# A change to a kernel

A Trainium2 kernel in raw Bass. Each change is traced through the code before it is run; then its result is given, and at the end why.

## The inputs

From the reference program:

~~~python
D_MODEL = 1024
BATCH = 1
SEQ = 256
DEPTH = 2
HEAD_DIM = 128
N_MEM_TOK = 256
MEM_HEADS = 4
MEM_W = MEM_HEADS * HEAD_DIM
A_GROUPS = ((128, 1), (512, 4), (2048, 16))
N_A_GROUPS = len(A_GROUPS)
A_HEADS = 8
A_W = A_HEADS * HEAD_DIM
B_Q_HEADS = 8
B_KV_HEADS = 2
B_GROUP = B_Q_HEADS // B_KV_HEADS
B_W = B_Q_HEADS * HEAD_DIM
B_KV_W = B_KV_HEADS * HEAD_DIM
MIX_W = A_W
BRANCH_W = MIX_W + MEM_W
IN_A = 3 * N_A_GROUPS * A_W + MEM_W + BRANCH_W
IN_B = B_W + 2 * B_KV_W + MEM_W + BRANCH_W
ROPE_THETA = 500000.0
ROT_DIM_A = HEAD_DIM // 4
AXIAL_THETA = 10000.0
GRID_W = 64
Q_BLOCK = 128
EPS = 1e-6
N_A = (DEPTH + 1) // 2
N_B = DEPTH // 2
HEAD_DIM_2 = 64
ROPE_THETA_2 = 10000.0
A_KV_HEADS = 2
A_WINDOW = 128
B_HEADS = 4
IDX_HEADS = 4
IDX_DIM = 64
IDX_TOPK_MAX = 256
IDX_W_SCALE = (IDX_HEADS * IDX_DIM) ** -0.5
C_HEADS = 4
C_NOPE = 64
C_ROPE = 32
C_V = 64
C_Q_RANK = 256
C_KV_RANK = 128
A_Q = A_HEADS * HEAD_DIM_2
A_KV = A_KV_HEADS * HEAD_DIM_2
B_KV = HEAD_DIM_2
def setup_inputs(seed=0):
    out = dict(first_inputs(seed))
    for name, value in second_inputs(seed + 1).items():
        if name != "x":
            out[name + "_2"] = value
    return out
def setup_inputs(seed=0):
    import zlib
    import numpy as np
    out = dict(_drawn_inputs(seed))
    spreads = {}
    factors = {'norm_g': 3.528,
     'mem_norm_g': 8.0,
     'mem_qn_g': 8.0,
     'mem_kn_g': 7.062,
     'qn_a': 8.0,
     'kn_a': 8.0,
     'qn_b': 8.0,
     'kn_b': 8.0,
     'attn_sinks_2': 22.945,
     'c_q_norm_g_2': 8.0,
     'c_kv_norm_g_2': 8.0}
    for name, (base, spread) in spreads.items():
        noise = np.random.default_rng([zlib.crc32(name.encode()), seed]).standard_normal(out[name].shape)
        drawn = base * np.exp(spread * noise) if base else spread * noise
        out[name] = __import__('jax').numpy.asarray(drawn.astype(out[name].dtype))
    for name, factor in factors.items():
        out[name] = (out[name] * factor).astype(out[name].dtype)
    return out
~~~

## The kernel

This version passes the check below. Parts that the changes do not touch are left out, as marked.

~~~python
TOK, D, P = 256, 1024, 128
BIG = 1e30
MARK = -3e38
def constants():
    import numpy as np
    f = np.float32
    parts, cols, at = ([], []), {}, [0, 0]
    def put(name, a, n=0):
        a = np.ascontiguousarray(a, dtype=f).reshape(P, -1)
        cols[name] = (at[n], at[n] + a.shape[1])
        at[n] += a.shape[1]
        parts[n].append(a)
# ... lines 13 to 18 left out
    at[1] = keep = at[0]
# ... lines 20 to 50 left out
class Lane:
    def __init__(self, e, sem, done, counted):
        self.e, self.sem, self.done, self.counted = e, sem, done, counted
        self.n, self.passed, self.q, self.cut, self.stop = 0, {}, 0, 0, 0
    def wait_ge(self, *points):
        for point in points:
            if point is not None and self.passed.get(id(point[0]), 0) < point[1]:
                self.passed[id(point[0])] = point[1]
                self.e.wait_ge(*point)
    def did(self, *event):
        self.n += 1
        if event and not self.counted:
            self.done[event] = (self.sem, self.n)
        return self.sem, 1
    def last(self):
        return (self.sem, self.n) if self.n else None
    def follow(self):
        self.wait_ge(self.last())
        return self.e
# ... lines 70 to 77 left out
class BankOf(dict):
    def __init__(self, first):
        self.first = first
    def __missing__(self, event):
        return self.first
class Bank:
    def __init__(self, t):
        self.t, self.free = t, None
def program(nc, t, out, cols, keep):
# ... lines 87 to 93 left out
    MUL, ADD, SUB, MAX = ALU.mult, ALU.add, ALU.subtract, ALU.max
    COPY, EXP, LN, SQUARE = ACT.Copy, ACT.Exp, ACT.Ln, ACT.Square
# ... lines 96 to 109 left out
    def bc(ap, shape):
        return ap.to_broadcast(shape)
# ... lines 112 to 116 left out
    ident = K("ident")
    rows = sb("rows", P, 1568)
    gcol = sb("gcol", P, 48)
    X = sb("X", P, 2, D)
# ... lines 121 to 124 left out
    qT = sb("qT", P, 4, TOK)
    kT = sb("kT", P, 4, TOK)
    S = sb("S", P, 2, 4, TOK)
    PT = sb("PT", P, 2, 2, 4, P)
    Y = sb("Y", P, 2, 1536)
# ... lines 130 to 133 left out
    H2 = arena[:, :].rearrange("p (t c) -> p t c", t=2)
# ... lines 135 to 150 left out
    maskR = sb("maskR", P, 2, TOK, dt=F32R)
# ... lines 152 to 168 left out
    QC, KVC, KF = qkv[0]
    cT = mKT
    yT2 = [sb("yT2H", P, 8, TOK, at=("hTL", 0), dt=F32R), sb("yT2L", P, 8, TOK, at=("T0", 0), dt=F32R)]
    qL = [Y[:, n, 1024:1536].rearrange("p (j n) -> p j n", j=2) for n in range(2)]
    kL = [kT[:, 1:3, :], sb("kL1", P, 2, TOK, at=("qkv1", 9216))]
    maskC = sb("maskC", P, 2, TOK, at=("qkv1", 4096), dt=F32R)
    ALPHA = float((2 * 2) ** 0.25)
    SC = float(P) ** -0.5
    free6 = qkv_set[1][:, :, :, :].rearrange("p a b c -> p (a b c)").rearrange("p (s a n) -> p s a n", s=6, a=2)
    W = free6[:, 1, :, :]
# ... lines 179 to 182 left out
    SG = sb("SG", P, 2, 16)
    gT = sb("gT", 16, TOK)
    GB = free6[:, 2, :, :]
    hid = [sb(f"hid{n}", P, 2, TOK, at=("S", 2048 * n), dt=F32R) for n in range(4)]
# ... lines 187 to 191 left out
    OH = sb("OH", P, 2, 512, at=("qT", 0), dt=F32R)
# ... lines 193 to 196 left out
    def small(n, *name):
        if name not in small_of:
            if small_at[0] + n > 512:
                small_at[0] = 0
            small_of[name] = small_at[0]
            small_at[0] += n
        a = small_of[name]
        return sm[:, a:a + n]
# ... lines 205 to 215 left out
    def R(name):
        a, b = row_at[name]
        return rows[:, a:b]
    def over_rows(ap, n):
        return ap.rearrange("l n -> (l n)").unsqueeze(0).to_broadcast([P, n])
# ... lines 221 to 225 left out
    def slab(name, width, pieces):
        slab_at[name], slab_w[name] = 2 * len(halves), width
        halves.extend(pieces)
    def cols_slab(name, w, a, b):
        v = w[:, a:b].rearrange("(k p) n -> p k n", p=P)
        slab(name, b - a, [(lambda r: r[:, 0:4 * (b - a)].rearrange("p (k n) -> p k n", k=4), [v[:, 4 * h:4 * h + 4, :]]) for h in range(2)])
# ... lines 232 to 237 stand in the diff
    def down_slab(name, e, l):
        v = t["w_down_2"][l, e].rearrange("(k p) n -> p k n", p=P)
        slab(name, 1024, [(lambda r: r[:, :].rearrange("p (k n) -> p k n", k=2), [v])])
    wa, wb = t["w_in_a"][0], t["w_in_b"][0]
    cols_slab("mk0", t["w_mem_kv"][0], 0, 512)
    cols_slab("mv0", t["w_mem_kv"][0], 512, 1024)
    for u, (hb, g) in enumerate(UN):
# ... lines 245 to 251 left out
    for n in OUT_ORDER:
        slab(f"o0{n}", 1024, by_rows(t["w_out"][0], 4 * n))
# ... lines 254 to 259 left out
    for n in OUT_ORDER_1:
        cols_slab(f"g1{n}", wb, 2048 + 512 * n, 2560 + 512 * n)
    for n in OUT_ORDER_1:
        slab(f"o1{n}", 1024, by_rows(t["w_out"][1], 4 * n))
# ... lines 264 to 272 stand in the diff
                down_slab(f"dn{l}{e - 1}", e - 1, l)
        down_slab(f"dn{l}15", 15, l)
    def start(name):
        return slab_at[name]
# ... lines 277 to 282 left out
    for h, (_, srcs) in enumerate(halves):
# ... lines 284 to 299 left out
    w_high, w_low, w_used = sem("w_high"), sem("w_low"), sem("w_used")
# ... lines 301 to 307 left out
    done, bank_of, counted = {}, BankOf(banks[0]), []
    def at(*event):
        return done[event] if counted else done.get(event)
    def landed(q):
        return w_landed[ring_of[q // 2]], 16 * ring_count[q // 2]
    def write(pe, act, dve, pool, sp, branch):
        for b in banks:
            b.free = None
        turn = {"proj": 0, "att": 0}
        def nothing(n):
            pass
        def sp_load(until):
            while sp.q < min(until, len(halves)):
# ... lines 321 to 329 left out
                dst, a = view(ring[i]), 0
# ... lines 331 to 377 left out
        pe_ahead, pe_to, pe_upto = move(pe, pe_step)
        act_ahead, act_to, act_upto = move(act, act_step)
        dve_ahead, dve_to, dve_upto = move(dve, dve_step)
# ... lines 381 to 389 left out
        def to_heads(name, lhs, ready, dst, key=None):
            proj[name] = (lhs, ready, dst, key)
        def pe_proj_step(name, x, w, q):
            lhs, ready, _, _ = proj[name]
# ... lines 394 to 413 left out
        def pe_proj_by_tiles(name, meanwhile):
            lhs, ready, _, _ = proj[name]
# ... lines 416 to 419 left out
            for i in range(2):
# ... lines 421 to 423 left out
                for kk in range(8):
# ... lines 425 to 427 left out
                    pe.wait_ge((w_low, q + kk // 2 + 1), ready(kk, i))
# ... lines 429 to 434 left out
        def act_proj_out(name):
            _, _, dst, key = proj[name]
            for i in range(2):
                act.wait_ge(at("proj", name, i), at("scale", *key) if key else None)
                act.e.activation(dst(i), bank_of["proj", name, i].t[:, 0:slab_w[name]], COPY,
                                 scale=factor(key)[:, i:i + 1] if key else 1.0).then_inc(*act.did("kept", name, i))
        def kept(name):
            return at("kept", name, 1)
        def y_chunks(label, k, n):
# ... lines 444 to 456 stand in the diff
                        pe.wait_ge(b.free)
                        b.free = at("added", label, i, n)
                    mm = mm3(b.t[:, :], [z[:, 0, i * P:(i + 1) * P] for z in lhs], [z[:, 0, n * 512:(n + 1) * 512] for z in w], k == 0, k == steps - 1)
# ... lines 460 to 464 left out
            if k == steps - 1:
                turn["proj"] = 2
        def pe_out_last_two(label, meanwhile):
            q = pe.q
            pe.q += 2
            k = 10 if label[0] == "o" else 6
            y = y_chunks(label, k, 2)
            for i in range(2):
# ... lines 473 to 479 stand in the diff
                            mm.then_inc(w_used, 1)
                        elif d == 1:
                            mm.then_inc(*pe.did("out", label, i, n))
            done["out", label, 1, 1] = (w_used, q + 2)
            turn["proj"] = 2
        def dve_out(label, tiles=range(2)):
            dve.wait_ge((d_x, 16))
            for i in tiles:
                for n in range(2):
                    x = X[:, i, n * 512:(n + 1) * 512]
                    dve.wait_ge(at("out", label, i, n))
                    dve.e.scalar_tensor_tensor(x, x, 1.0, banks[2 * i + n].t[:, :], MUL, ADD).then_inc(*dve.did("added", label, i, n))
        def att_bank(event, free):
            turn["att"] = (turn["att"] + 1) % 4
            b = bank_of[event] = banks[4 + turn["att"]]
            pe.wait_ge(b.free)
            b.free = free
            return b
        def pe_flip(key, src, n, ready, taken="act"):
            for j0 in range(0, n, 2):
# ... lines 500 to 502 left out
                for j in range(j0, j0 + k):
                    for i in range(2):
                        o = b.t[:, (j - j0) * TOK + i * P:(j - j0) * TOK + (i + 1) * P]
                        tr = pe.e.transpose(o, src(i, j), ident)
# ... lines 507 to 513 left out
        def act_flip_high(key, n, dst, gain=None, meanwhile=nothing):
# ... lines 515 to 523 left out
        def dve_flip_low(key, n, dst, gain=None, meanwhile=nothing):
# ... lines 525 to 539 left out
        def dve_root(key, ss, n, scale, eps, r=None):
# ... lines 541 to 546 left out
            dve.follow().scalar_tensor_tensor(r, a, 1.5, y, ADD, MUL).then_inc(*dve.did("scale", *key))
# ... lines 548 to 562 left out
        def act_head_norm(key, buf, ready, free, n=4, rope=True, off=0):
# ... lines 564 to 569 left out
        def dve_head_norm(key, buf, n=4, gain=None, idx=None, half=None, off=0, amid=None):
# ... lines 571 to 576 left out
            dve.follow().tensor_reduce(ss.rearrange("p (t h) -> p t h", t=2), sq.rearrange("p t (h d) -> p t h d", d=P), AX, ADD).then_inc(*dve.did("sum", *key))
# ... lines 578 to 580 left out
            if gain is not None:
# ... lines 582 to 584 left out
                dve.follow().tensor_tensor(v, v, bc(gain.unsqueeze(1).unsqueeze(1), [P, 2, n, P]), MUL).then_inc(*dve.did("heads", *key))
                return
            s = T0[:, :, 0:n * 2 * half].rearrange("p t (h d) -> p t h d", h=n)
            for x in range(2):
                dve.follow().tensor_tensor(
                    s[:, :, :, x * half:(x + 1) * half], v[:, :, :, (1 - x) * half:(2 - x) * half],
                    bc(TS[half][idx][:, :, x * half:(x + 1) * half].unsqueeze(2), [P, 2, n, half]), MUL).then_inc(*dve.did())
            dve_ahead(1)
            dve.follow().tensor_tensor(v, v, bc(TA[:, idx, :, :].unsqueeze(2), [P, 2, n, P]), MUL).then_inc(*dve.did())
            r32 = v[:, :, :, 0:2 * half]
            dve.follow().tensor_tensor(r32, r32, s, ADD).then_inc(*dve.did("heads", *key))
        def dve_tables(idx, c, s, half, gains):
            dve.wait_ge((d_const, 16), (d_rows, 112))
            for n, gname in enumerate(gains):
                g = R(gname)
                dve.follow().tensor_tensor(TA[:, idx + n, :, :], K(c, 2), bc(g.unsqueeze(1), [P, 2, P]), MUL).then_inc(*dve.did())
                for x in range(2):
                    dve.follow().tensor_tensor(
# ... lines 603 to 612 stand in the diff
        def score_bank(u, x):
            n = u.nk * P
            return bank_of["scores", u.name, x].t[:, 0:4 // u.n_banks * n].rearrange("p (h k) -> p h k", k=n)
        def pe_scores(u, taken="exp"):
            n, i, k = u.nk * P, u.i, u.k0 * P
            for x in range(u.n_banks):
                att_bank(("scores", u.name, x), at(taken, u.name, x if u.n_banks == 2 else 1))
            if u.mask is not None:
                pe.wait_ge(at(*u.mask[1]))
                for x in range(u.n_banks):
                    pe.e.matmul(score_bank(u, x), identR[:, :], bc(u.mask[0].unsqueeze(1), [P, 4 // u.n_banks, n]), start=True, stop=False)
            pe.wait_ge(*u.ready)
            each = 4 // u.n_banks
            for s in range(4):
                mm = pe.e.matmul(score_bank(u, s // each)[:, s % each, :], u.qh(s)[:, i * P:(i + 1) * P], u.kh(s)[:, k:k + n],
                                 start=u.mask is None, stop=u.mask is None or s % each == each - 1)
                if s % each == each - 1:
                    mm.then_inc(*pe.did("scores", u.name, s // each))
        def dve_max(u):
            nb, each = small(4, "nb", u.name), 4 // u.n_banks
            for x in range(u.n_banks):
                h = slice(each * x, each * x + each)
                dve.wait_ge(at("scores", u.name, x))
# ... lines 636 to 642 stand in the diff
            n, nb = u.nk * P, small(4, "nb", u.name)
            each = 4 // u.n_banks
            for s in range(4):
                act.wait_ge(at("max", u.name, s // each))
                act.e.activation(u.S[:, s, 0:n], score_bank(u, s // each)[:, s % each, :], EXP, bias=nb[:, s:s + 1], scale=u.scale,
                                 accum_out=u.den[:, s:s + 1]).then_inc(*act.did("exp", u.name, s // 2))
            if u.sink is not None:
                es = small(4, "es", u.name)
                act.wait_ge(at("es", u.name))
                act.e.activation(es, es, EXP).then_inc(*act.did("sink", u.name))
# ... lines 653 to 666 stand in the diff
                b = att_bank(("turn", u.name, kt), at("emit", u.name) if kt == 0 else at("PT", u.name, 1))
                for s in range(4):
                    pe.wait_ge(at("exp", u.name, s // 2))
                    tr = pe.e.transpose(b.t[:, s * P:(s + 1) * P], u.S[:, s, kt * P:(kt + 1) * P], ident)
                tr.then_inc(*pe.did("turn", u.name, kt))
        def act_turn(u):
            for kt in range(u.nk):
                act.wait_ge(at("turn", u.name, kt))
                act.e.activation(u.PT[:, kt, :, :].rearrange("p h q -> p (h q)"), bank_of["turn", u.name, kt].t[:, :], COPY).then_inc(
                    *act.did("PT", u.name, kt))
        def pe_values(u):
            b = bank_of["turn", u.name, 0]
            pe.wait_ge(*u.v_ready)
            for kt in range(u.nk):
                pe.wait_ge(at("PT", u.name, kt))
# ... lines 682 to 687 stand in the diff
                dve.wait_ge(at("values", u.name))
                dve.follow().tensor_tensor(dst, bank_of["turn", u.name, 0].t[:, 0:4 * dv].rearrange("p (h d) -> p h d", h=4),
                                           bc(r.unsqueeze(2), [P, 4, dv]), MUL).then_inc(*dve.did("emit", u.name))
            return emit
        def pe_run(units, between, behind_scores=nothing):
            for n, u in enumerate(units):
                pe_scores(u)
                behind_scores(n)
                if n:
# ... lines 697 to 726 stand in the diff
            n = int(name[2])
            g, o = G[:, :, n * 512:(n + 1) * 512], T0[:, :, 512:1024]
            if step == 0:
                act.wait_ge(*free)
                act.wait_ge(kept(name))
                act.e.activation(o, g, EXP, scale=-1.0).then_inc(*act.did("sigmoid", name, 0))
            else:
# ... lines 734 to 736 left out
                else:
                    act.e.activation(o, o, EXP, scale=-1.0).then_inc(*act.did("sigmoid", name, 2))
# ... lines 739 to 746 left out
        def pe_flip_y(label, a, n, src, *ready):
            for j0 in range(0, n, 2):
                b = att_bank(("yT", label, a + j0), at("yT", label, a + j0))
                pe.wait_ge(*ready)
                for j in range(j0, j0 + 2):
                    for i in range(2):
                        o = b.t[:, (j - j0) * TOK:(j - j0 + 1) * TOK]
                        if label == "o0":
                            o = o.rearrange("p (c r) -> p r c", r=4)[:, 2 * i:2 * i + 2, :]
                            tr = pe.e.transpose(o, src(i, j), ident)
                        else:
                            tr = pe.e.transpose(o[:, i * P:(i + 1) * P], src(i, j), ident)
                tr.then_inc(*pe.did("turned", "yT", label, a + j0))
        def y_columns(label, j0):
            return y_chunks(label, j0, 2), bank_of["yT", label, j0].t[:, :].rearrange("p (j n) -> p j n", j=2)
        def act_flip_y(label, a, n):
            for j0 in range(a, a + n, 2):
                (high, _), o = y_columns(label, j0)
                act.wait_ge(at("turned", "yT", label, j0))
                act.e.activation(high, o, COPY).then_inc(*act.did("high", "yT", label, j0))
        def dve_flip_y(label, a, n):
            for j0 in range(a, a + n, 2):
# ... lines 769 to 791 stand in the diff
        def gate_dst(n):
            return lambda i: G[:, i, n * 512:(n + 1) * 512]
        for n, dst in (("mk0", qkv[1][1]), ("mv0", mV)):
            to_heads(n, mhT, lambda kk, i: at("mhT", 0, kk - kk % 2), lambda i, dst=dst: dst[:, i, :], ("mem", 0))
        for n, dst in (("mk1", qkv[1][1]), ("mv1", mV)):
            to_heads(n, mhT, lambda kk, i: at("mhT", 1, kk - kk % 2), lambda i, dst=dst: dst[:, i, :], ("mem", 1))
        def from_h(name, which, dst):
            to_heads(name, hT, lambda kk, i: at("hT", which, kk - kk % 2), dst, ("x", "AB".index(which)))
# ... lines 800 to 811 left out
        def few(n):
            return mx1[:, n % 4, :], den1[:, n % 4, :]
        def group_emit(hb, g, i):
            def emit(u):
                values = bank_of["turn", u.name, 0].t[:, :]
                dve.wait_ge(at("values", u.name))
                if g < 2 and hb:
                    dve.follow().tensor_tensor(oG[:, g, i, :], values, G[:, i, 512:1024], MUL).then_inc(*dve.did("emit", u.name))
                elif g < 2 or (hb, i) == (0, 1):
                    dve.follow().tensor_copy(oG[:, g, i, :], values).then_inc(*dve.did("emit", u.name))
                else:
                    if hb:
                        dve.wait_ge(at("gate shared", i))
                    dve.follow().tensor_tensor(oG[:, 1, i, :], values, oG[:, 2, i, :], MUL).then_inc(*dve.did("emit", u.name))
                    dve.follow().tensor_tensor(Y[:, i, hb * 512:(hb + 1) * 512], oG[:, 0, i, :], oG[:, 1, i, :], ADD).then_inc(*dve.did("gated", "o0", hb))
            return emit
        def group_units(u):
            hb, g = UN[u]
            v = qkv[u % 2][2]
            return [Unit(("A", u, i), i, 1 if g else 2, lambda s: qT[:, s, :], lambda s: kT[:, s, :],
                         lambda s, kt, i=i: v[:, i if g else kt, s * P:(s + 1) * P], P, SC, (maskR[:, 0, 0:P] if g else maskR[:, i, :], ("mask", u)), mxA[:, g, i, :], denA[:, g, i, :], group_emit(hb, g, i),
# ... lines 833 to 837 left out
        def pair_units():
            return [Unit(("B", j, i), i, 2, lambda s, j=j: (qT, qT2)[j][:, s, :], lambda s, j=j: kT[:, j, :],
                         lambda s, kt, j=j: kvb[:, kt, 256 + j * P:256 + (j + 1) * P], P, SC,
                         None, *few(2 * j + i), dve_normalized(Y[:, i, j * 512:(j + 1) * 512].rearrange("p (h d) -> p h d", h=4), P),
                         [at("qTB", j, 2), at("kTB", 0)], [kept("bkv")]) for j in range(2) for i in range(2)]
        def chunk(buf, off=0):
# ... lines 844 to 885 left out
        def pe_layer_a():
# ... lines 887 to 899 left out
            for u in range(6):
# ... lines 901 to 914 left out
                units = group_units(u)
# ... lines 916 to 936 left out
        def act_layer_a():
# ... lines 938 to 953 left out
            for u in range(6):
# ... lines 955 to 972 left out
                units = group_units(u)
# ... lines 974 to 1005 left out
        def dve_layer_a():
# ... lines 1007 to 1024 left out
            for u in range(6):
# ... lines 1026 to 1029 left out
                    dve.follow().tensor_copy(maskR[:, 0, 0:P], K(f"mA{g}")).then_inc(*dve.did("mask", u))
# ... lines 1031 to 1044 left out
                units = group_units(u)
# ... lines 1046 to 1101 left out
            dve.follow().tensor_tensor(e3, e3, bc(SS.unsqueeze(1), [P, 3, 8]), MUL).then_inc(*dve.did("shares", hb))
# ... lines 1103 to 1132 left out
            M, SS, e3 = small(4, "M", 1, i), small(4, "SS", 1, i), tile_weights(i)
# ... lines 1134 to 1142 left out
            dve.follow().tensor_tensor(e3, e3, bc(SS.unsqueeze(1), [P, 3, 4]), MUL).then_inc(*dve.did("shares", 1, i))
# ... lines 1144 to 1195 left out
        def act_layer_b():
# ... lines 1197 to 1253 left out
            units = mem_units(1) + pair_units()
# ... lines 1255 to 1324 left out
        def dve_added(i, key, ready, sums_in=None):
# ... lines 1326 to 1352 left out
        def pe_flip_x(i, name, src, ready):
            for c, j0 in enumerate((0, 4)):
                b = att_bank(("xT", name, i, j0), (first_turned, c + 1) if name == "exit" else at("xT", name, i, j0))
                pe.wait_ge(ready[c])
                for j in range(4):
                    a = (j0 + j) * P
                    tr = pe.e.transpose(b.t[:, j * P:(j + 1) * P], src[:, i, a:a + P] if src is X else src[:, a:a + P], ident)
# ... lines 1360 to 1365 left out
        def dve_flip_x(i, name):
            for j0 in (0, 4):
                dve.wait_ge(at("high", "xT", name, i, j0))
                dve.e.tensor_tensor(hT[1][:, j0:j0 + 4, i * P:(i + 1) * P], bank_of["xT", name, i, j0].t[:, :].rearrange("p (j n) -> p j n", j=4),
                                    hT[0][:, j0:j0 + 4, i * P:(i + 1) * P].bitcast(F32), SUB).then_inc(*dve.did("xT", name, i, j0))
        def act_flip_exit(way):
            for j0 in (0, 4):
                act.wait_ge(at("turned", "xT", "exit", 0, j0))
                act.e.activation(hT[0][:, j0:j0 + 4, 0:P], bank_of["xT", "exit", 0, j0].t[:, :].rearrange("p (j n) -> p j n", j=4),
                                 COPY).then_inc(*act.did("high", "exit", way, j0))
        def dve_flip_exit(way):
            for j0 in (0, 4):
                dve.wait_ge(at("high", "exit", way, j0))
                dve.e.tensor_tensor(hT[1][:, j0:j0 + 4, 0:P], bank_of["xT", "exit", 0, j0].t[:, :].rearrange("p (j n) -> p j n", j=4),
                                    hT[0][:, j0:j0 + 4, 0:P].bitcast(F32), SUB).then_inc(first_turned, 1)
        def dve_rotate(src, dst, n, w, c, s, *name, scratch=T0):
            h = w // 2
            tmp = scratch[:, :, 0:n * w].rearrange("p t (h d) -> p t h d", h=n)
            dve.follow().tensor_tensor(dst, src, bc(K(c, 2).unsqueeze(2), [P, 2, n, w]), MUL).then_inc(*dve.did())
            for x in range(2):
                dve.follow().tensor_tensor(tmp[:, :, :, x * h:(x + 1) * h], src[:, :, :, (1 - x) * h:(2 - x) * h],
                                           bc(K(s, 2)[:, :, x * h:(x + 1) * h].unsqueeze(2), [P, 2, n, h]), MUL).then_inc(*dve.did())
            dve.follow().tensor_tensor(dst, dst, tmp, ADD).then_inc(*dve.did(*name))
        def index_units(l):
# ... lines 1390 to 1419 stand in the diff
                pe_flip_x(0, "exit", X, [(first_normed, 1), (first_normed, 2)])
            second = [at("added", "o1", 1, c) if l == 0 else (second_normed, c + 1) for c in range(2)]
            def second_tile():
                pe_flip_x(1, l, X, second)
                bias = att_bank(("shift", l), at("shift", l))
                pe.wait_ge((d_late, 32))
                for k_ in range(8):
                    mm = pe.e.matmul(bias.t[:, 0:16], gcol[:, 32 + 8 * l + k_:33 + 8 * l + k_].to_broadcast([P, P]), wr[:, k_, :], start=k_ == 0, stop=k_ == 7)
                mm.then_inc(*pe.did("shift product", l))
            turn["proj"] = 2
            pe_proj_by_tiles(f"h{l}0", second_tile)
            pe_upto(f"h{l}1")
            pe_ahead(3)
            for j0, js in ((0, (0, 1)), (2, (2,))):
                b = att_bank(("cT", l, j0), at("cT", l, j0))
                pe.wait_ge(at("latent", l))
                for j in js:
                    for i in range(2):
                        tr = pe.e.transpose(b.t[:, (j - j0) * TOK + i * P:(j - j0) * TOK + (i + 1) * P], H2[:, i, 1476 + j * P:1604 + j * P], ident)
                tr.then_inc(*pe.did("turned", "cT", l, j0))
# ... lines 1440 to 1452 left out
            pe_flip(("qI", l), chunk(HR, 1024), 2, [at("index", l)])
# ... lines 1454 to 1458 left out
            for name, src in (("qL", QC), ("kL", KF)):
                for j0 in (0, 2):
                    b = att_bank((name, l, j0), at(name, l, j0))
                    pe.wait_ge(at("turns", l))
                    for j in (j0, j0 + 1):
                        for i in range(2):
                            o = (j - j0) * TOK + i * P
                            tr = pe.e.transpose(b.t[0:96, o:o + P], src[:, i, 96 * j:96 * j + 96], ident)
# ... lines 1467 to 1497 stand in the diff
                pe_idle(4, banks[2 + i])
                b = banks[i]
                pe.wait_ge(b.free)
# ... lines 1501 to 1505 left out
            pe_idle(12, att_bank(("idle", l, 2), None))
            b = att_bank(("rank", l), at("rank", l))
# ... lines 1508 to 1514 left out
        def flip_one(key, src, *ready):
            b = att_bank((*key, 0), at(*key, 0))
            pe.wait_ge(*ready)
            for i in range(2):
                tr = pe.e.transpose(b.t[:, i * P:(i + 1) * P], src(i), ident)
            tr.then_inc(*pe.did("turned", *key, 0))
        def act_mix_layer(l):
# ... lines 1522 to 1551 left out
            def relu(u):
                n = u.nk * P
                for x in range(u.n_banks):
                    act.wait_ge(at("scores", u.name, x))
                    act.e.activation(u.S[:, 4 // u.n_banks * x:4 // u.n_banks * (x + 1), 0:n], score_bank(u, x), ACT.Relu).then_inc(
# ... lines 1557 to 1561 left out
            for name, dst in (("qL", qL), ("kL", kL)):
                for j0 in (0, 2):
                    act.wait_ge(at("turned", name, l, j0))
                    act.e.activation(dst[j0 // 2][0:96, :, :], bank_of[name, l, j0].t[0:96, :].rearrange("p (j n) -> p j n", j=2), COPY).then_inc(
                        *act.did(name, l, j0))
            relu(index[1])
            latent, others = mix_units(l)
            def between(n):
                act_ahead(1)
                if n == 3:
# ... lines 1572 to 1592 stand in the diff
                for j0 in (0, 4):
                    act.wait_ge(at("turned", "xT", ("router", l), i, j0))
                    act.e.activation(xT[:, j0:j0 + 4, i * P:(i + 1) * P], bank_of["xT", ("router", l), i, j0].t[:, :].rearrange("p (j n) -> p j n", j=4),
                                     COPY).then_inc(*act.did("xT", ("router", l), i, j0))
            act.wait_ge(at("logits", l, 1))
            act.e.activation(small(32, "n32", 0, l), small(32, "n32", 0, l), EXP, scale=-1.0).then_inc(*act.did("scores", l))
            for i in range(2):
                act.wait_ge(at("x", f"p{l}", i, 1))
                act.e.activation(xs[0][:, i, :], X[:, i, :], COPY).then_inc(*act.did("xs_high", l, i))
# ... lines 1602 to 1604 left out
        def dve_mix_layer(l):
# ... lines 1606 to 1610 left out
            dve.follow().tensor_copy(maskR[:, :, :], K("mW", 2)).then_inc(*dve.did("maskW", l))
            dve.follow().tensor_copy(maskC[:, :, :], K("mC", 2)).then_inc(*dve.did("maskC", l))
# ... lines 1613 to 1621 left out
                    dve.follow().scalar_tensor_tensor(H2[:, i, a:a + w], H2[:, i, a:a + w], r[:, i:i + 1], R(f"{g}{l}"), MUL, MUL).then_inc(*dve.did("latent", l))
# ... lines 1623 to 1657 left out
            def best_mask(i):
# ... lines 1659 to 1661 left out
                dve.follow().tensor_tensor(mB[:, i, 0:n], w, K("mC", 2)[:, i, 0:n], ADD).then_inc(*dve.did("chosen", l, i))
# ... lines 1663 to 1668 left out
            latent, others = mix_units(l)
            def between(n):
# ... lines 1671 to 1676 left out
                    index_scores(index[1])
                if n == 3:
                    best(0, 3)
                if n == 4:
# ... lines 1681 to 1687 stand in the diff
                    dve_rotate(heads(H2, 768, 5), heads(HR, 640, 5), 5, 64, "cH", "sH", scratch=KF)
                    dve.follow().tensor_copy(HR[:, :, 960:1024], HR[:, :, 896:960]).then_inc(*dve.did("sparse", l))
                if n == 1:
                    best_mask(0)
                if 0 < n < 5:
# ... lines 1693 to 1708 stand in the diff
                dve_middle(i, (f"p{l}",), ln_loaded(l, 1))
            for i in range(2):
                dve_row_scale(i, (f"p{l}",))
            dve_scaled(0, (f"p{l}",))
# ... lines 1713 to 1716 left out
        def dve_xs_low(l, i):
            dve.wait_ge(at("xs_high", l, i))
            dve.follow().tensor_tensor(xs[1][:, i, :], X[:, i, :], xs[0][:, i, :].bitcast(F32), SUB).then_inc(*dve.did("xs", l))
        def dve_route(l):
# ... lines 1721 to 1724 left out
            for i in range(2):
                dve.wait_ge(at("router", l, i))
                dve.follow().scalar_tensor_tensor(n32[0][:, 16 * i:16 * i + 16], banks[i].t[:, 0:16], small(1, "r", "ln", i, f"p{l}")[:, 0:1],
                                                  small(16, "shift", l), MUL, ADD).then_inc(*dve.did("logits", l, i))
# ... lines 1729 to 1776 left out
        def pe_all(l):
# ... lines 1778 to 1782 left out
            for i in range(2):
                tr = pe.e.transpose(b.t[0:16, i * P:(i + 1) * P], SG[:, i, :], ident)
# ... lines 1785 to 1901 left out
        def dve_finish(l, way, ready, sums_in=(None, None)):
# ... lines 1903 to 1927 left out
        def pe_few(l):
# ... lines 1929 to 1949 left out
            def turned(e):
                b = att_bank((*way, "turn", e), at(*way, "gh", e))
                pe.wait_ge(at(*way, "hid", e))
                for f_ in range(2):
                    tr = pe.e.transpose(b.t[:, f_ * P:(f_ + 1) * P], T0[:, e % 2, 256 + f_ * P:256 + (f_ + 1) * P], ident)
# ... lines 1955 to 1990 left out
            for e in range(16):
# ... lines 1992 to 2008 left out
                if e in (1, 2):
                    i = e - 1
                    b = att_bank((*way, "OHT", i), at(*way, "OHT", i))
                    for g in range(4):
                        tr = pe.e.transpose(b.t[:, g * P:(g + 1) * P], OH[:, i, g * P:(g + 1) * P].bitcast(F32), ident)
# ... lines 2014 to 2026 left out
        def act_few(l):
# ... lines 2028 to 2034 left out
            def turned(e):
# ... lines 2036 to 2071 left out
        def dve_few(l):
# ... lines 2073 to 2081 left out
            def turned(e):
                dve.wait_ge(at(*way, "gh_high", e))
                z = gh[2 * (e % 2):2 * (e % 2) + 2]
                dve.e.tensor_tensor(z[1][:, :, :], bank_of[(*way, "turn", e)].t[:, 0:256].rearrange("p (f n) -> p f n", f=2),
                                    z[0][:, :, :].bitcast(F32), SUB).then_inc(*dve.did(*way, "gh", e))
# ... lines 2087 to 2189 left out
~~~

## The check

Each version is built for the chip and then run in the instruction-level simulator with its race detector on. The run must end, and the outputs must be finite and agree with the reference within bounds. A version can fail by a data race, a semaphore race, a deadlock, NaN or inf, wrong values, a read of memory that it has not written, or a refusal by the build. The simulator fills memory that was never written with NaN and refuses most reads of bytes that still belong to an earlier tile. The race detector takes semaphore waits and drains, with what follows from them, as order. Queue order serves between TensorE's matmuls and transposes, except in the row-tile case below; on another engine it does not order a compute instruction's write after an earlier compute instruction's read, whatever the distance. It also counts as data races, when nothing orders them, two engines on one PSUM bank and 32-partition quadrant, reads included; two matmuls from different row tiles of one tiling mode into one bank and quadrant; and two Pool instructions in which different Q7 cores both read or both write the same 16 partitions, the cores being counted from each operand's start partition. A wait on an engine's compute instruction covers its earlier compute instructions. Most reads of SBUF or PSUM bytes last written under another tensor's name are refused, padding included.

## Change 1, to the kernel above

~~~diff
--- before.py
+++ after.py
@@ -232,6 +232,9 @@
     def by_rows(w, k0):
         v = w[k0 * P:(k0 + 4) * P, :].rearrange("(k p) n -> p k n", p=P)
         return [(lambda r: r[:, :].rearrange("p (k n) -> p k n", k=2), [v[:, 2 * h:2 * h + 2, :]]) for h in range(2)]
+    def two_chunks(w, a, b):
+        v = w.rearrange("(k p) n -> p k n", p=P)
+        return [(lambda r: r[:, :].rearrange("p (k n) -> p k n", k=2), [v[:, a:b + 1:b - a, :]])]
     def gate_up(name, e, l):
         v = [t[n][l, e].rearrange("(k p) n -> p k n", p=P) for n in ("w_gate_2", "w_up_2")]
         slab(name, 512, [(lambda r: r[:, :].rearrange("p (k n) -> p k n", k=4), [a[:, 4 * h:4 * h + 4, :] for a in v]) for h in range(2)])
@@ -264,9 +267,8 @@
     for l in range(2):
         for n, (a, b) in enumerate(SPLITS):
             cols_slab(f"h{l}{n}", t["w_in_2"][l], a, b)
-        four = by_rows(t["w_out_2"][l], 0) + by_rows(t["w_out_2"][l], 4)
-        slab(f"p{l}0", 1024, [four[3], four[0]])
-        slab(f"p{l}1", 1024, [four[1], four[2]])
+        slab(f"p{l}0", 1024, two_chunks(t["w_out_2"][l], 6, 7) + two_chunks(t["w_out_2"][l], 0, 2))
+        slab(f"p{l}1", 1024, two_chunks(t["w_out_2"][l], 1, 3) + two_chunks(t["w_out_2"][l], 4, 5))
         for e in range(16):
             gate_up(f"gu{l}{e}", e, l)
             if e:
@@ -444,13 +446,18 @@
             if label[0] == "p":
                 return [z[:, k:k + n, :] for z in yT2]
             return [yTH[:, k:k + n, :], yTL[0][:, k:k + n, :] if k < 4 else yTL[1][:, k - 4:k - 4 + n, :]]
+        def y_ready(label, k, i):
+            if label[0] == "o":
+                return at("yT", label, k - k % 2)
+            l = int(label[1])
+            return at("yT", (("C", l, i), ("W", l, 0, i), ("W", l, 1, i), ("S", l, i))[k // 2])
         def pe_out_step(name, x, w, q):
             label = name[:2]
             order = {"o0": OUT_ORDER, "o1": OUT_ORDER_1}.get(label, [0, 1])
             k, steps = 4 * order.index(int(name[2])) + x, 4 * len(order)
             lhs = y_chunks(label, k, 1)
-            pe.wait_ge(at("yT", label, k - k % 2))
-            for i in range(2):
+            for i in range(2):
+                pe.wait_ge(y_ready(label, k, i))
                 for n in range(2):
                     b = banks[2 * i + n]
                     if k == 0:
@@ -473,7 +480,7 @@
                 for d in range(2):
                     meanwhile(i, d)
                     w = quarter_parts(q + d)
-                    pe.wait_ge((w_low, q + d + 1), at("yT", label, k) if label[0] == "o" else at("yT", label, k, i))
+                    pe.wait_ge((w_low, q + d + 1), y_ready(label, k, i))
                     for n in range(2):
                         mm = mm3(banks[2 * i + n].t[:, :], [z[:, d, i * P:(i + 1) * P] for z in y], [z[:, 0, n * 512:(n + 1) * 512] for z in w], False, d == 1)
                         if i == 1 and n == 1:
@@ -603,10 +610,11 @@
                         TS[half][idx + n][:, :, x * half:(x + 1) * half], K(s, 2)[:, :, x * half:(x + 1) * half],
                         bc(g[:, (1 - x) * half:(2 - x) * half].unsqueeze(1), [P, 2, half]), MUL).then_inc(*dve.did("tables", c))
         class Unit:
-            def __init__(self, name, i, nk, qh, kh, vh, dv, scale, mask, mx, den, emit, ready, v_ready, sink=None, k0=0, n_banks=None):
+            def __init__(self, name, i, nk, qh, kh, vh, dv, scale, mask, mx, den, emit, ready, v_ready, sink=None, k0=0, n_banks=None, pairs=None, chunk=0):
                 self.name, self.i, self.nk, self.qh, self.kh, self.vh, self.dv, self.scale, self.mask = name, i, nk, qh, kh, vh, dv, scale, mask
                 self.mx, self.den, self.emit, self.ready, self.v_ready, self.sink, self.k0 = mx, den, emit, ready, v_ready, sink, k0
                 self.n_banks = n_banks or nk
+                self.pairs, self.chunk = pairs, chunk
                 parity[0] ^= 1
                 self.S, self.PT = S[:, parity[0], :, :], PT[:, parity[0], :, :, :]
         parity = [0]
@@ -636,7 +644,7 @@
                 dve.follow().tensor_reduce(u.mx[:, h], score_bank(u, x), AX, MAX).then_inc(*dve.did())
                 if u.sink is not None:
                     dve.wait_ge((d_rows, 160))
-                    dve.follow().scalar_tensor_tensor(u.mx[:, h], u.mx[:, h], u.scale, u.sink[:, h], MUL, MAX).then_inc(*dve.did())
+                    dve.follow().scalar_tensor_tensor(u.mx[:, h], u.mx[:, h], u.scale, u.sink[:, x, :], MUL, MAX).then_inc(*dve.did())
                 dve.follow().tensor_scalar(nb[:, h], u.mx[:, h], -1.0 if u.sink is not None else -u.scale, None, MUL).then_inc(
                     *dve.did("max", u.name, x))
         def act_exp(u):
@@ -653,14 +661,14 @@
         def dve_sink(u):
             if u.sink is not None:
                 es, nb = small(4, "es", u.name), small(4, "nb", u.name)
-                dve.follow().tensor_tensor(es, u.sink, nb, ADD).then_inc(*dve.did("es", u.name))
+                dve.follow().tensor_tensor(es.rearrange("p (x j) -> p x j", x=2), u.sink, nb.rearrange("p (x j) -> p x j", x=2), ADD).then_inc(*dve.did("es", u.name))
         def dve_one_over_sum(u):
             r = small(4, "r", u.name)
             dve.wait_ge(at("exp", u.name, 1))
             if u.sink is not None:
                 dve.wait_ge(at("sink", u.name))
                 dve.follow().tensor_tensor(u.den, u.den, small(4, "es", u.name), ADD).then_inc(*dve.did())
-            dve.follow().reciprocal(r, u.den).then_inc(*dve.did())
+            dve.follow().reciprocal(r, u.den).then_inc(*dve.did("one over sum", u.name))
             return r
         def pe_turn(u):
             for kt in range(u.nk):
@@ -682,6 +690,28 @@
                 for s in range(4):
                     mm = pe.e.matmul(b.t[:, s * u.dv:(s + 1) * u.dv], u.PT[:, kt, s, :], u.vh(s, kt), start=kt + s == 0, stop=kt == u.nk - 1, skip_group_check=True)
             mm.then_inc(*pe.did("values", u.name))
+        def pe_values_turned(u):
+            b = bank_of["turn", u.name, 0]
+            r = small(4, "r", u.name)
+            pe.wait_ge(*u.v_ready)
+            pe.wait_ge(at("PT", u.name, 0), at("one over sum", u.name))
+            for c, (a, z) in enumerate(u.pairs):
+                tr = pe.e.transpose(b.t[:, 256 + c * P:256 + (c + 1) * P], bc(r[:, a:z + 1:z - a].unsqueeze(2), [P, 2, 64]), ident)
+            tr.then_inc(*pe.did("shares", u.name))
+            for kt in range(u.nk):
+                pe.wait_ge(at("PT", u.name, kt))
+                for c, pair in enumerate(u.pairs):
+                    for n, s in enumerate(pair):
+                        mm = pe.e.matmul(b.t[64 * n:64 * n + 64, c * P:(c + 1) * P], u.vh(s, kt), u.PT[:, kt, s, :],
+                                         start=kt + c == 0, stop=kt == u.nk - 1, skip_group_check=True)
+            mm.then_inc(*pe.did("values", u.name))
+        def dve_turned_emit(u):
+            b = bank_of["turn", u.name, 0].t
+            dve.wait_ge(at("values", u.name), at("shares kept", u.name))
+            dve.follow().tensor_tensor(mix_output(u), b[:, 0:256], mix_output(u), MUL).then_inc(*dve.did("emit", u.name))
+        def act_one_over(u):
+            act.wait_ge(at("shares", u.name))
+            act.e.activation(mix_output(u), bank_of["turn", u.name, 0].t[:, 256:512], COPY).then_inc(*act.did("shares kept", u.name))
         def dve_normalized(dst, dv):
             def emit(u):
                 r = dve_one_over_sum(u)
@@ -697,30 +727,38 @@
                     pe_turn(units[n - 1])
                 between(2 * n)
                 if n:
-                    pe_values(units[n - 1])
+                    (pe_values_turned if units[n - 1].pairs else pe_values)(units[n - 1])
                 between(2 * n + 1)
             pe_turn(units[-1])
             between(2 * len(units))
-            pe_values(units[-1])
+            (pe_values_turned if units[-1].pairs else pe_values)(units[-1])
         def act_run(units, between, behind_scores=nothing):
             for n, u in enumerate(units):
                 behind_scores(n)
                 if n:
                     act_turn(units[n - 1])
                 act_exp(u)
+                if n and units[n - 1].pairs:
+                    act_one_over(units[n - 1])
                 between(2 * n)
                 between(2 * n + 1)
             act_turn(units[-1])
+            if units[-1].pairs:
+                act_one_over(units[-1])
             between(2 * len(units))
         def dve_run(units, between, behind_scores=nothing):
             for n, u in enumerate(units):
                 dve_max(u)
                 dve_sink(u)
+                if n and units[n - 1].pairs:
+                    dve_one_over_sum(units[n - 1])
                 behind_scores(n)
                 between(2 * n)
                 if n:
                     units[n - 1].emit(units[n - 1])
                 between(2 * n + 1)
+            if units[-1].pairs:
+                dve_one_over_sum(units[-1])
             between(2 * len(units))
             units[-1].emit(units[-1])
         def act_silu(name, step, *free):
@@ -769,23 +807,18 @@
                 (high, low), o = y_columns(label, j0)
                 dve.wait_ge(at("high", "yT", label, j0))
                 dve.e.tensor_tensor(low, o, high.bitcast(F32), SUB).then_inc(*dve.did("yT", label, j0))
-        def pe_flip_y_tile(label, a, i, src, ready):
-            b = att_bank(("yT", label, a, i), at("yT", label, a, i))
-            pe.wait_ge(ready)
-            for j in range(2):
-                tr = pe.e.transpose(b.t[:, j * P:(j + 1) * P], src(i, j), ident)
-            tr.then_inc(*pe.did("turned", "yT", label, a, i))
-        def y_columns_tile(label, a, i):
-            dst = [z[:, a:a + 2, i * P:(i + 1) * P] for z in yT2]
-            return dst, bank_of["yT", label, a, i].t[:, 0:2 * P].rearrange("p (j n) -> p j n", j=2)
-        def act_flip_y_tile(label, a, i):
-            (high, _), o = y_columns_tile(label, a, i)
-            act.wait_ge(at("turned", "yT", label, a, i))
-            act.e.activation(high, o, COPY).then_inc(*act.did("high", "yT", label, a, i))
-        def dve_flip_y_tile(label, a, i):
-            (high, low), o = y_columns_tile(label, a, i)
-            dve.wait_ge(at("high", "yT", label, a, i))
-            dve.e.tensor_tensor(low, o, high.bitcast(F32), SUB).then_inc(*dve.did("yT", label, a, i))
+        def y_part(u):
+            return [z[:, u.chunk:u.chunk + 2, u.i * P:(u.i + 1) * P] for z in yT2]
+        def mix_output(u):
+            a = 128 * u.chunk
+            return Y[:, u.i, a:a + 256]
+        def act_y_high(u):
+            act.wait_ge(at("emit", u.name))
+            act.e.activation(y_part(u)[0], mix_output(u).rearrange("p (c n) -> p c n", c=2), COPY).then_inc(*act.did("high", "yT", u.name))
+        def dve_y_low(u):
+            high, low = y_part(u)
+            dve.wait_ge(at("high", "yT", u.name))
+            dve.e.tensor_tensor(low, mix_output(u).rearrange("p (c n) -> p c n", c=2), high.bitcast(F32), SUB).then_inc(*dve.did("yT", u.name))
         def dve_gated(label, n):
             c = slice(n * 512, (n + 1) * 512)
             dve.follow().tensor_tensor(Y[:, :, c], Y[:, :, c], G[:, :, c], MUL).then_inc(*dve.did("gated", label, n))
@@ -1390,30 +1423,20 @@
             return [Unit(("I", l, i), i, i + 1, lambda s: qI[(s // 2) * 64:(s // 2) * 64 + 64, s % 2, :],
                          lambda s: kI[(s // 2) * 64:(s // 2) * 64 + 64, 0, :], None, 64, 1.0, None, None, None, None,
                          [at("qI", l, 0), at("kI", l, 0)], None, n_banks=2) for i in range(2)]
-        def dve_by_pairs(i):
-            def emit(u):
-                r = dve_one_over_sum(u)
-                y = Y[:, i, 512:768].rearrange("p (b a d) -> p a b d", a=2, b=2)
-                dve.wait_ge(at("values", u.name))
-                for x in range(2):
-                    dve.follow().tensor_tensor(
-                        y[:, x, :, :], bank_of["turn", u.name, 0].t[:, 128 * x:128 * x + 128].rearrange("p (b d) -> p b d", b=2),
-                        bc(r[:, 2 * x:2 * x + 2].unsqueeze(2), [P, 2, 64]), MUL).then_inc(*dve.did("emit", u.name))
-            return emit
         def mix_units(l):
+            sinks = R(f"sink{l}").rearrange("p (x u j) -> p u x j", x=2, u=2)
             latent = [Unit(("C", l, i), i, i + 1, lambda s: qL[s // 2][0:96, s % 2, :], lambda s: kL[s // 2][0:96, s % 2, :], lambda s, kt: KVC[:, kt, s * P + 64:s * P + 128], 64,
-                           96.0 ** -0.5, (maskC[:, i, 0:P * (i + 1)], ("maskC", l)), *few(i), dve_normalized(Y[:, i, 768:1024].rearrange("p (h d) -> p h d", h=4), 64),
-                           [at("qL", l, 2), at("kL", l, 2)], [at("KVC", l, 1)]) for i in range(2)]
-            windowed = [Unit(("W", l, x, i), i, i + 1, lambda s, x=x: qT[64 * x:64 * x + 64, s, :], lambda s, x=x: kT[64 * x:64 * x + 64, 0, :],
-                             lambda s, kt, x=x: H2[:, kt, 640 + 64 * x:704 + 64 * x], 64, 0.125, (maskR[:, i, 0:P * (i + 1)], ("maskW", l)), *few(2 * x + i),
-                             dve_normalized(Y[:, i, 256 * x:256 * x + 256].rearrange("p (h d) -> p h d", h=4), 64),
-                             [at("qT3", l, 2), at("kT3", l, 0)], [kept(f"h{l}3")],
-                             sink=R(f"sink{l}")[:, 4 * x:4 * x + 4]) for x in range(2) for i in range(2)]
+                           96.0 ** -0.5, (maskC[:, i, 0:P * (i + 1)], ("maskC", l)), *few(i), dve_turned_emit,
+                           [at("qL", l, 2), at("kL", l, 2)], [at("KVC", l, 1)], pairs=((0, 1), (2, 3)), chunk=0) for i in range(2)]
+            windowed = [Unit(("W", l, x, i), i, i + 1, lambda s, x=x: qT[s // 2 * 64:s // 2 * 64 + 64, 2 * x + s % 2, :], lambda s: kT[s // 2 * 64:s // 2 * 64 + 64, 0, :],
+                             lambda s, kt: H2[:, kt, 640 + s // 2 * 64:704 + s // 2 * 64], 64, 0.125, (maskR[:, i, 0:P * (i + 1)], ("maskW", l)), *few(2 * x + i),
+                             dve_turned_emit, [at("qT3", l, 2), at("kT3", l, 0)], [kept(f"h{l}3")],
+                             sink=sinks[:, x, :, :], n_banks=2, pairs=((0, 1), (2, 3)), chunk=2 + 2 * x) for x in range(2) for i in range(2)]
             chosen = [Unit(("S", l, i), i, i + 1, lambda s: qI[(s // 2) * 64:(s // 2) * 64 + 64, s % 2, :],
                            lambda s: kI[(s // 2) * 64:(s // 2) * 64 + 64, 0, :], lambda s, kt: H2[:, kt, 1088:1152], 64, 0.125, (mB[:, i, 0:P * (i + 1)], ("chosen", l, i)),
-                           *few(2 + i), dve_by_pairs(i), [at("qS", l, 0), at("kS", l, 0)], [kept(f"h{l}1")], n_banks=2) for i in range(2)]
+                           *few(2 + i), dve_turned_emit, [at("qS", l, 0), at("kS", l, 0)], [kept(f"h{l}1")], n_banks=2, pairs=((0, 2), (1, 3)), chunk=6) for i in range(2)]
             return latent, windowed + chosen
-        OUT_AT = {5: (0, 2, 2), 9: (2, 2, 4)}
+        OUT_AT = {5: 4, 9: 6}
         def pe_mix_layer(l):
             if l:
                 turn["att"] = 3
@@ -1467,31 +1490,23 @@
                     tr.then_inc(*pe.did("turned", name, l, j0))
             pe_scores(index[1], "relu")
             latent, others = mix_units(l)
-            def outputs(a, n, at_):
-                pe_flip_y(f"p{l}", at_, n, lambda i, j: Y[:, i, (a + j) * P:(a + j + 1) * P], at("emit", {6: latent[1], 0: others[1], 2: others[3], 4: others[5]}[a].name))
             def between(n):
                 pe_ahead(1)
                 if n == 3:
                     pe_flip(("qT3", l), chunk(HR), 4, [at("queries", l)])
             pe_run(latent, between)
             flip_one(("kT3", l), lambda i: HR[:, i, 512:640], at("windowed", l))
-            outputs(6, 2, 0)
             pe_upto(f"p{l}0", 2)
-            def last_outputs(i):
-                pe_flip_y_tile(f"p{l}", 6, i, lambda i, j: Y[:, i, (4 + j) * P:(5 + j) * P], at("emit", others[4 + i].name))
             def between(n):
-                if n == 12:
-                    last_outputs(0)
                 if n % 2 == 0 and n:
                     pe_ahead(1)
                 if n == 5:
                     pe_flip(("qS", l), chunk(HR, 640), 2, [at("sparse", l)])
                     flip_one(("kS", l), lambda i: HR[:, i, 896:1024], at("sparse", l))
                 if n in OUT_AT:
-                    outputs(*OUT_AT[n])
-                    pe_upto(f"p{l}0", OUT_AT[n][2] + 2)
+                    pe_upto(f"p{l}0", OUT_AT[n])
             pe_run(others, between)
-            pe_out_last_two(f"p{l}", lambda i, d: last_outputs(1) if (i, d) == (0, 1) else None)
+            pe_out_last_two(f"p{l}", lambda i, d: None)
             assert pe.q == end(f"p{l}1")
             for i in range(2):
                 pe_flip_x(i, ("router", l), middle[i], [at("middle", f"p{l}", i, c) for c in range(2)])
@@ -1572,21 +1587,21 @@
                     act_flip(("qT3", l), 4, qT)
             act_run(latent, between)
             act_flip(("kT3", l), 1, kT)
-            act_flip_y(f"p{l}", 0, 2)
+            for u in latent:
+                act_y_high(u)
             act_upto(f"p{l}0", 2)
             def between(n):
-                if n == 12:
-                    act_flip_y_tile(f"p{l}", 6, 0)
                 if n % 2 == 0 and n:
                     act_ahead(1)
                 if n == 5:
                     act_flip(("qS", l), 2, qI)
                     act_flip(("kS", l), 1, kI)
+                if n % 2 == 1 and n > 1:
+                    act_y_high(others[n // 2 - 1])
                 if n in OUT_AT:
-                    act_flip_y(f"p{l}", OUT_AT[n][2], 2)
-                    act_upto(f"p{l}0", OUT_AT[n][2] + 2)
+                    act_upto(f"p{l}0", OUT_AT[n])
             act_run(others, between)
-            act_flip_y_tile(f"p{l}", 6, 1)
+            act_y_high(others[5])
             act_to(f"p{l}1")
             for i in range(2):
                 act_add_and_norm(i, (f"p{l}",))
@@ -1681,7 +1696,8 @@
                     dve.wait_ge(kept(f"h{l}3"))
                     dve_rotate(heads(H2, 512, 2), heads(HR, 512, 2), 2, 64, "cH", "sH", "windowed", l)
             dve_run(latent, between)
-            dve_flip_y(f"p{l}", 0, 2)
+            for u in latent:
+                dve_y_low(u)
             dve_upto(f"p{l}0", 2)
             def behind_scores(n):
                 if n == 0:
@@ -1693,16 +1709,17 @@
                     best(1, 2)
                 if n == 4:
                     best_mask(1)
+                if n > 1:
+                    dve_y_low(others[n - 2])
             def between(n):
                 if n == 12:
-                    dve_flip_y_tile(f"p{l}", 6, 0)
+                    dve_y_low(others[4])
                 if n % 2 == 1 and n > 1 or n == 12:
                     dve_ahead(1)
                 if n in OUT_AT:
-                    dve_flip_y(f"p{l}", OUT_AT[n][2], 2)
-                    dve_upto(f"p{l}0", OUT_AT[n][2] + 2)
+                    dve_upto(f"p{l}0", OUT_AT[n])
             dve_run(others, between, behind_scores)
-            dve_flip_y_tile(f"p{l}", 6, 1)
+            dve_y_low(others[5])
             dve.q = end(f"p{l}1")
             for i in range(2):
                 dve_added(i, (f"p{l}",), [at("out", f"p{l}", i, c) for c in range(2)])
~~~

### Trace

1. The diff, hunk by hunk.
   - `two_chunks`, `p{l}0` and `p{l}1`: row chunks of `w_out_2` are regrouped as (6,7), (0,2), (1,3), (4,5).
   - `y_ready`, `pe_out_step`, `pe_out_last_two`: waits become per token tile and per unit name.
   - `Unit`: gains `pairs` and `chunk`.
   - `dve_max`, `dve_sink`: the sink becomes a [P,2,2] view.
   - `dve_one_over_sum`: publishes "one over sum".
   - New `pe_values_turned`, `dve_turned_emit`, `act_one_over`: they use the bank of `("turn", u.name, 0)` and `Y`.
   - The three run loops place these calls.
   - `act_y_high` and `dve_y_low` replace the flips of Y through PSUM; they write `yT2`.
   - `mix_units`, `OUT_AT` and the between functions change to match.

2. Weight slices. `v[:, a:b + 1:b - a, :]` gives 6:8:1, 0:3:2, 1:4:2 and 4:6:1, two chunks each. The view has k=2 and n=1024, as in `by_rows`. Slots 0..7 of yT therefore meet chunks 6,7,0,2,1,3,4,5. These shapes close.

3. Do the heads match those chunks? Windowed unit x reads `qT[s // 2 * 64..., 2 * x + s % 2]`. The old unit put head 4·half+chunk there, so s=0..3 at x=0 are heads 0,1,4,5. Pairs (0,1) and (2,3) give chunks 0 and 2. At x=1 the heads are 2,3,6,7, giving chunks 1 and 3. The value slice uses `s // 2`, the matching KV head. The sink index 4x+2u+j gives the same heads. For the chosen units, the old output view was `(b a d)` with a=s//2 and b=s%2, so s=0,2 are heads 0,1 and s=1,3 are heads 2,3; pairs ((0,2),(1,3)) agree. The latent units are in plain order. The order closes.

4. Row tiles in the scores. The windowed units now use both 64-row halves. With `n_banks=2`, s=0,1 go to one bank and s=2,3 to the other, so two row tiles do not share a bank. Each bank is reserved through `att_bank`. This closes.

5. Accumulation flags in `pe_values_turned`. The reciprocal transposes write columns 256:384 and 384:512 of the bank. The value matmuls write `b.t[64 * n:64 * n + 64, c * P:(c + 1) * P]` with `start=kt + c == 0`. At kt=0, c=0, n=0 the flag clears quadrants 0 and 1; n=1 clears quadrants 2 and 3. At c=1 the bits in columns 128:256 are clear, so the data overwrites. At kt=1 both pairs add. The Trainium skill's PSUM page says `first_mm` clears bits over the whole bank in the written quadrants but keeps data, so the reciprocals in 256:512 survive. The values come out correctly.

6. Layout of the reciprocals. For pair (0,2) the slice is `r[:, 0:3:2]`, widened to [P,2,64]. Transposed, partitions 0:64 hold 1/sum of s=0 by query and 64:128 that of s=2. This matches the value halves. The slices for (0,1), (2,3) and (1,3) are 0:2:1, 2:4:1 and 1:4:2. `dve_turned_emit` has one PSUM input and one SBUF input, both [P,256], which is legal.

7. Deadlock question: does PE's wait on "one over sum" close a cycle? Unit n-1 is turned after scores n. DVE runs `dve_max(units[n])`, then the reciprocal of n-1, before its emit. ACT runs `act_turn(n-1)`, `act_exp(n)`, then `act_one_over(n-1)`. PE has issued scores n before values n-1, so each prerequisite is ahead. For the last unit, the reciprocal precedes `between(2 * len(units))`, and the emit follows. No cycle appears here.

8. Does `OUT_AT` deadlock? At trip 5 PE calls `pe_upto(f"p{l}0", 4)`, while `dve_y_low(others[1])` stands behind the max of unit 3. If the call issued steps at once, PE would wait before scores 3. The body of `move` is left out. The pair `pe_upto(f"h{l}1")`, `pe_ahead(3)` reads as a limit followed by steps, and then the next `pe_ahead(1)` is at trip 6, after scores 3. That reading closes, though the deciding line is not printed.

9. Who may touch the turn bank at once? Take latent unit 0, nk=1, with its bank called b.
   - PE writes the P transpose into b and signals "turn".
   - ACT copies b into PT and signals "PT", 0.
   - PE waits `at("PT", u.name, 0), at("one over sum", u.name)`, then writes columns 256:512 and does `tr.then_inc(*pe.did("shares", u.name))`.
   - PE then enters the value loop. Its only wait is `pe.wait_ge(at("PT", u.name, kt))`, already passed at kt=0, so four matmuls into b, columns 0:256, all 128 partitions, follow directly.
   - ACT waits `at("shares", u.name)` and reads `bank_of["turn", u.name, 0].t[:, 256:512]` into Y.
   
   Is there a wait between ACT's read and PE's matmuls? PE never waits for "shares kept"; only `dve_turned_emit` does. ACT waits for "shares", not for "values". Neither direction has an edge.

10. Does nk=2 add an edge? At kt=1 PE waits for "PT", 1. ACT issues that copy in `act_turn`, before `act_one_over`, so it says nothing of the later read. In any case the kt=0 matmuls stand ahead of it. The last unit runs `act_turn(units[-1])`, `act_one_over(units[-1])` and has the same gap.

11. Do disjoint columns rescue it? ACT reads 256:512 and PE writes 0:256, but both lie in one 2 KiB bank and cover all four quadrants. The Trainium skill's PSUM page states that a TensorE write and a ScalarE read on one bank and quadrant collide even at disjoint columns, and says to guard by bank and quadrant. The check counts the pair as a data race. The pair recurs in all eight units of each mix layer.

12. Remaining places. The bank's next owner waits for "emit", and DVE's emit waits for both "values" and "shares kept", so reuse is ordered. `act_y_high` waits for "emit" and writes only yT; `dve_y_low` waits for "high". At trips 3,5,7,9,11 ACT takes others 0..4, then others[5]; DVE takes 0..3 behind scores 2..5, then 4 at trip 12, then 5. All are covered. The DVE emit follows "values", the last matmul in program order, so that access is ordered.

13. Forecast. The unordered pair of step 9 is met at the first latent unit of the first mix layer, on any schedule, since no wait separates it. The hidden `move` body and the builder's treatment of the broadcast transpose operand are lesser doubts. The expected first failure is a PSUM bank conflict between TensorE's value matmuls and ScalarE's read of the transposed reciprocals.

Verdict before the run: it fails with a data race (chance of passing: 5 in 100).

### Result

The version was refused by the build.

~~~text
AssertionError: matmul: the stationary operand (lhsT) lowers to [[512, 128], [1, 2], [0, 64]], which must be a [K, M] pattern with exactly one free dimension (got 3 dims including the partition dim); slice or rearrange lhsT so its free dims merge (the compiler back end: "RHS AP can only have one free dimension")
  line 2168, in write: pe_mix_layer(l)
  line 1497, in pe_mix_layer: pe_run(latent, between)
  line 730, in pe_run: (pe_values_turned if units[n - 1].pairs else pe_values)(units[n - 1])
  line 699, in pe_values_turned: tr = pe.e.transpose(b.t[:, 256 + c * P:256 + (c + 1) * P], bc(r[:, a:z + 1:z - a].unsqueeze(2), [P, 2, 64]), ident)
~~~

## Trying a fix

The build refuses the first `pe.e.transpose` in `pe_values_turned`: its data is the stationary operand, and that may have only one free dimension. `bc(r[:, a:z + 1:z - a].unsqueeze(2), [P, 2, 64])` gives 128 partitions, then [1, 2] over the two heads and [0, 64] within each; steps 1 and 0 cannot merge. Step 6 checked the layout but not this rule. A repair can use one-head operands: `[P, 64]` with step 0, each transposed into the half of the partitions where that head's values land. This needs no new buffer, and `gcol` is already broadcast this way. The refusal came before any run, so the unordered pair of steps 9 to 11 would remain; PE must wait for "shares kept" before the value matmuls.

~~~diff
--- before.py
+++ after.py
@@ -696,7 +696,9 @@
             pe.wait_ge(*u.v_ready)
             pe.wait_ge(at("PT", u.name, 0), at("one over sum", u.name))
-            for c, (a, z) in enumerate(u.pairs):
-                tr = pe.e.transpose(b.t[:, 256 + c * P:256 + (c + 1) * P], bc(r[:, a:z + 1:z - a].unsqueeze(2), [P, 2, 64]), ident)
+            for c, pair in enumerate(u.pairs):
+                for n, s in enumerate(pair):
+                    tr = pe.e.transpose(b.t[64 * n:64 * n + 64, 256 + c * P:256 + (c + 1) * P], bc(r[:, s:s + 1], [P, 64]), ident)
             tr.then_inc(*pe.did("shares", u.name))
+            pe.wait_ge(at("shares kept", u.name))
             for kt in range(u.nk):
                 pe.wait_ge(at("PT", u.name, kt))
~~~

Each operand now has the single free dimension [0, 64], and four transposes fill the same 128 partitions and 256 columns. The added wait puts ACT's read before the value matmuls. ACT reaches that copy after `act_exp` of the next unit, whose scores PE has already issued, so the wait itself closes no cycle. What remains is the left-out `move`: a PE step between scores and values could need a later ACT step. Passing is more likely than not. Chance of passing: 66 in 100.

The patched version was refused by the build.

~~~text
DOES NOT COMPILE: (Matmult: I-6474)Source Kernel "kernel:"File "kernel.py",line 700 [INTERNAL_ERROR] [NCC_IBIR151] PSUM partition on transpose matrix multiplication outputs must be 0, got partition 64 instead!
[cut]
~~~

### A second try, on top of the first

The first fault is gone: the operand with one free dimension is accepted. The first patch fell short, because it wrote `pe.e.transpose` outputs to `b.t[64 * n:64 * n + 64, ...]`. At n=1 that starts at partition 64, and the message demands partition 0 of transpose outputs; 64 is the partition it got. The rule names transposes only, and the value matmuls already aim ordinary matmuls at those halves. The repair has to supply the same product without transpose mode: the stationary `[P, 64]` broadcast of one head's reciprocal against `ident` gives out[m, q] = r[q] on 64 partitions and 128 queries. Each such matmul is a whole group, with start and stop set. A later start clears bits, not data, so the shares stay. The wait for "shares kept" remains.

~~~diff
--- before.py
+++ after.py
@@ -698,5 +698,5 @@
             for c, pair in enumerate(u.pairs):
                 for n, s in enumerate(pair):
-                    tr = pe.e.transpose(b.t[64 * n:64 * n + 64, 256 + c * P:256 + (c + 1) * P], bc(r[:, s:s + 1], [P, 64]), ident)
+                    tr = pe.e.matmul(b.t[64 * n:64 * n + 64, 256 + c * P:256 + (c + 1) * P], bc(r[:, s:s + 1], [P, 64]), ident, start=True, stop=True)
             tr.then_inc(*pe.did("shares", u.name))
             pe.wait_ge(at("shares kept", u.name))
~~~

An ordinary matmul may start at partition 64, as the value matmuls of the change already assume, and every output column sums one reciprocal with zeros. The waits are unchanged, so ACT's read still precedes the value matmuls. Remaining risks are a build rule that also touches those value matmuls, a cycle through the left-out `move`, and rounding in the product with `ident`, which should be far inside the bounds. Passing is somewhat more likely than not. Chance of passing: 68 in 100.

The patched version passed the check.

The pass confirms that the build accepts the one-head broadcasts as ordinary matmuls at partition 64 and that the waits close no cycle in the simulator; the patched version was not run on a chip. The patch cures the refusal. No run tested the added wait alone. Another place to mend, which no run tried, is a `[P, 128]` SBUF copy per pair, transposed to partition 0.

## Why change 1 failed

The builder requires exactly one free dimension in the stationary operand; that rule comes from the first message. The two free dims do not merge here: the outer step does not equal the inner step times its count, 64 · 0 = 0. The steps are 1 for adjacent heads and 2 for pairs (0, 2) and (1, 3), so no pair in `u.pairs` passes.

Before the change, `dve_normalized` and `dve_by_pairs` gave the widened reciprocals to VectorE, so none was a stationary operand.

The second message gives a further rule: a transpose must write PSUM from partition 0, which the value matmuls here need not do.

On a chip. The build refuses this version, so no program exists and nothing reaches a chip.

The trace in hindsight. Step 6 failed. It took `[P,2,64]` only as a layout, worked out the slices and closed without listing the steps of the transposed operand. Step 13 then set "the builder's treatment of the broadcast transpose operand" among lesser doubts, untested. The mask matmul's `bc(u.mask[0].unsqueeze(1), ...)` is a moving operand and no precedent. The printed passing stationary broadcast, `gcol[...]` with `.to_broadcast([P, P])`, has one free dim.

Steps 9 to 11 found an ordering gap in the printed lines: ACT's read after "shares" beside PE's value matmuls in one bank. No run reached it, since the build stopped first; ranking it as the first failure was wrong. The patched version does not have it, because PE waits for "shares kept" before those matmuls.

To carry over. When a change gives a TensorE transpose its data, or a matmul its `lhsT`, as an access pattern with more than one free dimension, broadcast or not, write out its [step, count] pairs and check that the free dims merge into one, before tracing any ordering; for any transpose, check also that its PSUM output starts at partition 0.
